# A change to a kernel

A Trainium2 kernel in raw Bass. Each change is traced through the code before it is run; then its result is given, and at the end why.

## The inputs

From the reference program:

~~~python
D_MODEL = 1024
BATCH = 1
SEQ = 256
DEPTH = 1
GRID_W = 64
NA_HEADS = 8
NA_HEAD_DIM = 64
NA_WIN_ROWS_MAX = 8
NA_WIN_COLS = 16
NA_WIDTH = NA_HEADS * NA_HEAD_DIM
MLA_HEADS = 8
MLA_Q_RANK = 256
MLA_KV_RANK = 128
MLA_NOPE_DIM = 64
MLA_ROPE_DIM = 32
MLA_V_DIM = 64
MLA_QK_DIM = MLA_NOPE_DIM + MLA_ROPE_DIM
MLA_WIDTH = MLA_HEADS * MLA_V_DIM
ROPE_THETA = 10000.0
ATTN_BLOCK = 128
IN_SPLITS = (NA_WIDTH, NA_WIDTH, NA_WIDTH, MLA_Q_RANK, MLA_KV_RANK, MLA_ROPE_DIM, D_MODEL, D_MODEL)
IN_COLS = 3 * NA_WIDTH + MLA_Q_RANK + MLA_KV_RANK + MLA_ROPE_DIM + 2 * D_MODEL
N_EXPERTS = 64
TOP_K = 8
N_GROUPS = 8
TOPK_GROUPS = 4
EXPERT_FF = 256
SHARED_FF = 256
ROUTED_SCALE = 2.5
MOE_CHUNK = 128
EPS = 1e-6
NEG_BIG = -1e30
DEPTH_2 = 2
CTX_LEN = 256
CHUNK = 128
A_HEADS = 4
A_HEAD_DIM = 128
A_W = A_HEADS * A_HEAD_DIM
B_GROUPS = 4
B_GROUP_DIM = 128
B_W = B_GROUPS * B_GROUP_DIM
AB_IN = 3 * A_W + 2 * B_W
AB_OUT = A_W + B_W
C_HEADS = 16
C_KV_HEADS = 4
C_HEAD_DIM = 64
def setup_inputs(seed=0):
    out = dict(first_inputs(seed))
    for name, value in second_inputs(seed + 1).items():
        if name != "x":
            out[name + "_2"] = value
    return out
def setup_inputs(seed=0):
    import zlib
    import numpy as np
    out = dict(_drawn_inputs(seed))
    spreads = {}
    factors = {'g_norm1': 8.0,
     'g_na_q': 8.0,
     'g_na_k': 8.0,
     'na_rpb': 8.0,
     'g_q_lat': 8.0,
     'w_uq': 3.748,
     'g_kv_lat': 8.0,
     'g_mla_q': 8.0,
     'g_mla_k': 8.0,
     'ctx_2': 4.189,
     'norm_g_2': 7.477,
     'ada_b_2': 3.0,
     'v_norm_g_2': 8.0,
     'spatial_b_2': 8.0,
     'sink_logit_2': 8.0,
     'final_g_2': 2.884}
    for name, (base, spread) in spreads.items():
        noise = np.random.default_rng([zlib.crc32(name.encode()), seed]).standard_normal(out[name].shape)
        drawn = base * np.exp(spread * noise) if base else spread * noise
        out[name] = __import__('jax').numpy.asarray(drawn.astype(out[name].dtype))
    for name, factor in factors.items():
        out[name] = (out[name] * factor).astype(out[name].dtype)
    return out
~~~

## The kernel

This version passes the check below. Parts that the changes do not touch are left out, as marked.

~~~python
from contextlib import ExitStack
import numpy as np
import concourse.bass as bass
from concourse import mybir
ALU = mybir.AluOpType
ACT = mybir.ActivationFunctionType
F32 = mybir.dt.float32
BF16 = mybir.dt.bfloat16
I32 = mybir.dt.int32
U32 = mybir.dt.uint32
AXX = mybir.AxisListType.X
P = 128
D = 1024
KT = D // P
T = 256
TT = T // P
E = 64
# ... lines 18 to 21 left out
SLOTS = 64
# ... lines 23 to 30 left out
EPS = 1e-6
# ... lines 32 to 38 stand in the diff
                b2=48, vg=4, fg=8, ebias=64, sink=16, sb=512)
def offsets(widths):
    at, out = 0, {}
# ... lines 42 to 44 left out
    return out, at
# ... lines 46 to 52 stand in the diff
        sems = {}
        def S(name):
            if name not in sems:
# ... lines 56 to 68 stand in the diff
        ones = sb("ones", [P, P])
        rstd = sb("rstd", [P, 512])
# ... lines 71 to 79 left out
        def cc(name, a=0, b=None):
            src, at = (cs, C_AT) if name in C_AT else (cs2, C2_AT)
            lo, hi = at[name]
            return src[:, lo + a:(hi if b is None else lo + b)]
        def vv(name, a=0, b=None):
            lo, hi = V_AT[name]
            return ve[:, lo + a:(hi if b is None else lo + b)]
# ... lines 87 to 97 left out
        braw = ar(14336, 8 * RUN, 8, RUN)
# ... lines 99 to 104 left out
        small = pT[:, :, :].rearrange("p a b -> p (a b)")
        hbf = arena[:, 0:3072].bitcast(BF16).rearrange("p (q t d) -> p q t d", q=3, t=2)
        htok = ar(3072, 1024, 2, 512)
# ... lines 108 to 116 left out
        shg = ar(12352, 512, 2, 256)
        shu = ar(12864, 512, 2, 256)
        small2 = pr[:, :, :].rearrange("p a b -> p (a b)")
# ... lines 120 to 131 left out
        lg = small[:, 0:128].rearrange("p (a b) -> p a b", a=2)
# ... lines 133 to 142 left out
        pos1 = small[:, 1224:1352].rearrange("p (a b) -> p a b", a=2)
# ... lines 144 to 149 stand in the diff
        smt = ar(11264, 1024, 2, 512)
# ... lines 151 to 160 left out
        outT = ar(0, 2048, 8, 256)
# ... lines 162 to 166 left out
        def full(eng, name):
            b, n = place[name]
            eng.wait_ge(psum_full[b], n + 1)
        def done(eng, name):
            b, n = place[name]
            eng.wait_ge(psum_done[b], n + 1)
        def bk(name):
            return bank[place[name][0]]
        def emptied(ins, name):
            ins.then_inc(psum_done[place[name][0]], 1)
        slab_in = [S(f"slab_in{k}") for k in range(RING)]
        slabs = []
        slab_end = []
# ... lines 180 to 191 left out
        def probs(kind, h):
            if kind == "c":
# ... lines 194 to 199 stand in the diff
        PAIR_USE = ("gu_half", "gu_full", "d_full")
# ... lines 201 to 203 left out
        def _(pe):
            mmul = nc.tensor.matmul
            def open_group(name, b):
                if uses[b]:
                    pe.wait_ge(psum_done[b], uses[b])
                place[name] = (b, uses[b])
                uses[b] += 1
                return bank[b]
            def close_group(ins, name):
                ins.then_inc(psum_full[place[name][0]], 1)
# ... lines 214 to 219 left out
                return ring[:, n % RING, :], n
# ... lines 221 to 246 stand in the diff
                    if squared:
                        pe.wait_ge(S(squared), k + 1)
                    mm = mmul(o[:, 0:n_tok], ones[:], hT[:, k, 0:n_tok] if src is None else src(k),
                              start=(k == 0), stop=(k == tiles - 1))
                close_group(mm, name)
            def h_tile(name, k):
                pe.wait_ge(S(name), (2 if name in ("h3", "h4") else 1) * (k + 1))
            def t_tiles(tag, src, n_tiles, b, n_tok, ready=None):
                w, n = take_slab(src)
                w = w.rearrange("p (k c) -> p k c", k=8)
                for t in range(n_tiles):
                    name = (tag, t)
                    o = open_group(name, b[t % len(b)])
                    for k in range(KT):
                        if ready and t == 0:
                            h_tile(ready, k)
                        mm = mmul(o[:, 0:n_tok], w[:, k, t * P:(t + 1) * P], hT[:, k, 0:n_tok],
                                  start=(k == 0), stop=(k == KT - 1))
                    close_group(mm, name)
                slab_end[n] = name
# ... lines 267 to 279 left out
            def attention(kind):
# ... lines 281 to 323 left out
# ... lines 324 to 329 stand in the diff
                    turn(2 * i + 1)
                    values(i)
# ... lines 332 to 343 stand in the diff
# ... lines 344 to 365 left out
            def gate_tiles(s):
                t_tiles(f"gt{s}", ("in", 8 + s), 2, [1, 2], 256)
# ... lines 368 to 374 stand in the diff
# ... lines 375 to 390 left out
            for t in range(2):
# ... lines 392 to 398 stand in the diff
                close_group(mmul(o[0:96, :], cs[0:96, C_AT["perm96"][0]:C_AT["perm96"][1]],
# ... lines 400 to 402 left out
# ... lines 403 to 421 stand in the diff
                wa, na = take_slab(("pna", half))
                wb, nb = take_slab(("pmla", half))
                for t in range(4):
                    d = 4 * half + t
                    for tag, w, y0, b in (("pn", wa, 0, 0), ("pm", wb, 4, 1)):
# ... lines 427 to 430 left out
# ... lines 431 to 461 stand in the diff
            mmul(o[:, 64:128], ones[:], mask[:, 0, :], start=True, stop=False)
# ... lines 463 to 510 left out
                    mm = nc.tensor.transpose(bank[B_D][:, P * f:P * f + P], hid[:, P * f:P * f + P], cc("ident"))
                for t in range(TT):
                    mm = nc.tensor.transpose(bank[B_D][:, 2 * P + P * t:3 * P + P * t], selg[:, t, :], cc("ident"))
# ... lines 514 to 551 left out
                    mm = nc.tensor.transpose(o[:, P * k:P * k + P], acc[:, g // 2, at:at + P], cc("ident"))
# ... lines 553 to 624 left out
        def _(sp):
            def load(n):
                slot = n % RING
                src = slabs[n]
# ... lines 629 to 635 stand in the diff
                load(n)
            def pair_slabs(m, experts):
                for j in range(PER_E):
# ... lines 639 to 641 left out
                    else:
                        sp.wait_ge(S(PAIR_USE[j]), m)
                    for u in range(UN):
                        sp.dma_start(ring[:, (exp0 + UN * j + u) % RING, :], exp_d[experts[u], j]).then_inc(S(f"item_in{u}{j}"), 16)
# ... lines 646 to 658 left out
            for n in range(exp0 + RING, len(slabs)):
                if n < after + RING:
                    sp.wait_ge(S(PAIR_USE[(n - exp0 - RING) // UN]), more + PAIRS)
# ... lines 662 to 665 left out
        def _(pool):
            g = nc.gpsimd
            g.memset(silc[:], 0.0).then_inc(S("silc_zero"), 1)
# ... lines 669 to 675 stand in the diff
                    pool.wait_ge(S("rope_tab"), 1)
                    for gg in range(4):
                        full(pool, ("qsw", gg))
                        for hh in range(2):
# ... lines 680 to 687 stand in the diff
                    r = braw[:, h, :]
# ... lines 689 to 691 left out
                    g.tensor_tensor(bmask[:, h % 2, 256 * t:256 * t + 256].rearrange("p (a b) -> p a b", a=4),
                                    rev, mb, ALU.add).then_inc(S("bias_made"), 1)
            pool.wait_ge(S("x1"), 1)
            pool.dma_start(cs2, consts2_d).then_inc(S("const2_in"), 16)
            pool.dma_start(spat, spat_d).then_inc(S("const2_in"), 16)
        @block.scalar
        def _(act):
            a = nc.scalar
            steps = [0]
            def link(ins):
                steps[0] += 1
                ins.then_inc(S("act_step"), 1)
# ... lines 704 to 739 stand in the diff
                        n = k * (cols // 256) + s
# ... lines 741 to 747 left out
            for s in range(4):
                for t in range(2):
# ... lines 750 to 753 left out
                    a.activation(sqt[:, j % 2, 0:256], bk((f"qk{s}", t))[:, 0:256], ACT.Square).then_inc(S("sq_qk"), 1)
# ... lines 755 to 759 left out
            for t in range(2):
                full(act, ("ql", t))
                full(act, ("qkn", 6 + t))
                a.activation(sqt[:, t, 0:256], bk(("ql", t))[:, 0:256], ACT.Square).then_inc(S("sq_ql"), 1)
                emptied(a.copy(lat[:, t, :], bk(("ql", t))[:, 0:256]), ("ql", t))
            full(act, "kvl")
            a.activation(sqt[:, 0, 256:512], bk("kvl")[:, 0:256], ACT.Square).then_inc(S("sq_kvl"), 1)
            emptied(a.copy(lat[:, 2, :], bk("kvl")[:, 0:256]), "kvl")
            full(act, "krot")
# ... lines 769 to 785 stand in the diff
            for gg in range(4):
                full(act, ("uk", gg))
                emptied(a.copy(km[0:64, 2 * gg:2 * gg + 2, :].rearrange("p a b -> p (a b)"), bk(("uk", gg))[0:64, :]), ("uk", gg))
# ... lines 789 to 795 stand in the diff
                if gg >= 2:
# ... lines 797 to 809 stand in the diff
                    for h in (2 * i, 2 * i + 1):
                        act.wait_ge(S(kind + "_negmax"), h + 1)
# ... lines 812 to 815 left out
                        for t in range(TT):
                            o = probs(kind, h)[:, nk * t:nk * t + nk]
                            src = bk((kind, "s", h))[:, 256 * t:256 * t + 256] if kind == "mla" else o
# ... lines 819 to 821 left out
                        if kind == "mla":
# ... lines 823 to 830 stand in the diff
                            emptied(a.copy(pT[:, h % 2, 512 * j:512 * j + 512], bk((kind, "t", h, j))[:, :]), (kind, "t", h, j))
            attention("na")
# ... lines 833 to 848 stand in the diff
            def gathered(n, u):
                act.wait_ge(S("g_full"), n + 1)
                a.copy(xg[:, u, :], bank[B_G][:, :]).then_inc(S("xg_copied"), 1)
            def pair(m):
                act.wait_ge(S("gu_full"), m + 1)
                a.activation(sgt, bank[B_GU][:, 0:FF], ACT.Silu).then_inc(S("silu_made"), 1)
# ... lines 855 to 858 left out
                a.copy(yo[:, 512:1024], bank[B_D + 1][:, :]).then_inc(S("y_copied"), 1)
# ... lines 860 to 911 left out
            for k in range(KT):
                act.wait_ge(S("y_out"), k + 1)
                act.dma_start(out_d[:, k, :], outT[:, k, :]).then_inc(S("stored_out"), 16)
            act.wait_ge(S("stored_out"), 16 * KT)
        @block.vector
        def _(dve):
# ... lines 918 to 924 left out
            def signal(name):
                signals[0] += 1
# ... lines 927 to 941 stand in the diff
# ... lines 942 to 944 left out
                link(v.reciprocal(dst[0:parts, 0:cols], dst[0:parts, 0:cols]))
# ... lines 946 to 956 stand in the diff
            link(v.tensor_scalar(an, pf, cc("invf")[0:96, :], None, ALU.mult))
# ... lines 958 to 969 left out
# ... lines 970 to 979 stand in the diff
# ... lines 980 to 1007 left out
            def normalise(kind, h, nk):
                mx = att[:, h % 4, :]
                link(v.reciprocal(mx[:, 4:6], mx[:, 4:6]))
                for t in range(TT):
                    o = probs(kind, h)[:, nk * t:nk * t + nk]
                    last = v.tensor_scalar(o, o, mx[:, 4 + t:5 + t], None, ALU.mult)
                last.then_inc(S(kind + "_probs"), 1)
# ... lines 1015 to 1026 stand in the diff
                rs = bc(rope_s[0:96, :], [0, 2], [1, 256])
# ... lines 1028 to 1034 left out
                v.tensor_tensor(q, q, t2, ALU.add).then_inc(S("m_in"), 1)
# ... lines 1036 to 1074 left out
                emptied(v.scalar_tensor_tensor(out=probs("na", h), in0=bk(("na", "s", h))[:, :], scalar=0.125,
                                               in1=bmask[:, h % 2, :], op0=ALU.mult, op1=ALU.add), ("na", "s", h))
                done(dve, ("na", "s", h))
                link(v.tensor_reduce(att[:, h % 4, 0:2], probs("na", h).rearrange("p (a b) -> p a b", a=2), AXX, ALU.max))
# ... lines 1079 to 1081 left out
            for i in range(4):
                for h in (2 * i, 2 * i + 1):
                    dve.wait_ge(S("na_exp"), h + 1)
                    normalise("na", h, 256)
# ... lines 1086 to 1092 stand in the diff
            def mla_scores(h):
                full(dve, ("mla", "s", h))
                link(v.tensor_reduce(att[:, h % 4, 0:2], bk(("mla", "s", h))[:, :].rearrange("p (a b) -> p a b", a=2), AXX, ALU.max))
# ... lines 1096 to 1098 left out
            for i in range(4):
                for h in (2 * i, 2 * i + 1):
                    done(dve, ("mla", "s", h))
                    normalise("mla", h, 256)
# ... lines 1103 to 1114 stand in the diff
                t1, t2 = sqt[:, d % 2, 0:256], sqt[:, d % 2, 256:512]
                emptied(v.tensor_tensor(t1, bk(("pn", d))[:, 0:256], sgate[:, d, :], ALU.mult), ("pn", d))
                emptied(v.tensor_tensor(t2, bk(("pm", d))[:, 0:256], sgate[:, 8 + d, :], ALU.mult), ("pm", d))
                done(dve, ("pn", d))
# ... lines 1119 to 1126 stand in the diff
            done(dve, ("wo", 6))
            done(dve, ("wo", 7))
            signal("x1")
# ... lines 1130 to 1137 stand in the diff
                    last = v.max(m8[:, t, g, :], sel[:, t, 8 * g:8 * g + 8])
# ... lines 1139 to 1147 left out
                last = v.tensor_tensor(cmpb[:, t], cmpb[:, t], cc("gtri").rearrange("p (a b) -> p a b", a=8), ALU.mult)
# ... lines 1149 to 1156 left out
            for t in range(TT):
                last = v.max(top[:, t, :], sel[:, t, :])
            link(last)
            for t in range(TT):
# ... lines 1161 to 1166 stand in the diff
            link(v.tensor_reduce(den[:, 2:4], gatx[:, :, 0:64], AXX, ALU.add))
            link(v.reciprocal(den[:, 2:4], den[:, 2:4]))
            for t in range(TT):
                last = v.tensor_scalar(gatx[:, t, 0:64], gatx[:, t, 0:64], den[:, 2 + t:3 + t], 2.5, ALU.mult, ALU.mult)
            link(last)
# ... lines 1172 to 1183 stand in the diff
                emptied(v.tensor_tensor(shu[:, t, :], bk(("shu", t))[:, 0:256], shg[:, t, :], ALU.mult), ("shu", t))
# ... lines 1185 to 1198 left out
                    last = v.tensor_scalar(selb[:, u, t, :], cc("iota"), posx[:, t, bass.ds(code, 1)], None, ALU.is_equal)
# ... lines 1200 to 1202 left out
                    last = v.tensor_scalar(selg[:, t, SLOTS * u:SLOTS * u + SLOTS], cc("iota"), posx[:, t, bass.ds(code, 1)],
                                           gatx[:, t, bass.ds(code, 1)], ALU.is_equal, ALU.mult)
# ... lines 1205 to 1259 left out
            for g in range(4):
                t, hf = g // 2, g % 2
                full(dve, ("ac", g))
                for k in range(4):
                    d = 4 * hf + k
                    last = residual(None, d, P * t, P * t + P, mod1[:, 40 + d:41 + d], src=bk(("ac", g))[:, P * k:P * k + P])
# ... lines 1266 to 1268 left out
            def gains(layer):
# ... lines 1270 to 1276 stand in the diff
            scale_tiles("h3", 512, lambda k, s: gs[:, k, s:s + 1])
# ... lines 1278 to 1286 left out
            for t in range(4):
                v.tensor_scalar(vtok[:, t, :], vtok[:, t, :], bn[:, t, 12:13], bn[:, t, 13:14],
                                ALU.subtract, ALU.mult).then_inc(S("v_norm"), 1)
# ... lines 1290 to 1361 left out
# ... lines 1362 to 1368 stand in the diff
# ... lines 1369 to 1372 left out
def shape_constants():
    c, c2 = np.zeros((P, C_W), np.float64), np.zeros((P, C2_W), np.float64)
    def put(name, a):
        to, (lo, hi) = (c, C_AT[name]) if name in C_AT else (c2, C2_AT[name])
        a = np.asarray(a, np.float64)
# ... lines 1378 to 1384 stand in the diff
# ... lines 1385 to 1394 left out
    put("iota", np.tile(np.arange(SLOTS), (P, 1)))
# ... lines 1396 to 1419 left out
def kernel(**inputs):
# ... lines 1421 to 1429 left out
    c2 = np.stack([cols(x["c_2"][0]), cols(x["c_ctx_2"])], 2).reshape(P, 16)
    vec = dict(c=cols(x["c"][0]), c2=c2, b_ada=cols(x["b_ada"][0]), g1=cols(x["g_norm1"][0]),
# ... lines 1432 to 1434 left out
               fg=cols(x["final_g_2"]), ebias=rows(x["e_bias"][0]), sb=rows(x["spatial_b_2"][0]))
# ... lines 1436 to 1442 stand in the diff
# ... lines 1443 to 1460 left out
    stream = np.concatenate([part[k] for k in SLAB_COUNTS], 0)
    gu = np.stack([x["w_exp_gate"][0], x["w_exp_up"][0]], 2).reshape(E, 2, 4, P, 2 * FF)
    gu = gu.transpose(0, 1, 3, 2, 4).reshape(E, 2, P, SLAB)
    dn = x["w_exp_down"][0].reshape(E, 2, P, D).transpose(0, 2, 1, 3).reshape(E, 1, P, SLAB)
# ... lines 1465 to 1471 stand in the diff
    arrays = {k: np.ascontiguousarray(v) for k, v in arrays.items()}
# ... lines 1473 to 1478 stand in the diff
~~~

## The check

Each version is built for the chip and then run in the instruction-level simulator with its race detector on. The run must end, and the outputs must be finite and agree with the reference within bounds. A version can fail by a data race, a semaphore race, a deadlock, NaN or inf, wrong values, a read of memory that it has not written, or a refusal by the build. The simulator fills memory that was never written with NaN and refuses most reads of bytes that still belong to an earlier tile.

## Change 1, to the kernel above

~~~diff
--- before.py
+++ after.py
@@ -32,7 +32,7 @@
 NEG = -1e30
 TWO_PI = 2 * np.pi
 RUN = 5 * 31 + 64
-C_WIDTHS = dict(fold=2, ident=P, bones=P, perm96=96, tri=P, iota=SLOTS, namask=64, invf=1, gtri=64,
+C_WIDTHS = dict(fold=32, fold64=64, ident=P, bones=P, perm96=96, tri=P, iota=SLOTS, namask=64, invf=1, gtri=64,
                 codes=(ROUNDS - 1) * E)
 C2_WIDTHS = dict(perm128=P, dft_c=256, dft_l=4 * 256, cos2=256, sin2=256, wmask=2 * 512)
 V_WIDTHS = dict(c=8, c2=16, b_ada=48, g1=8, gq=1, gk=1, gql=2, gkv=1, gmq=1, gmk=1, g2=8, ng2=16,
@@ -46,7 +46,7 @@
 C_AT, C_W = offsets(C_WIDTHS)
 C2_AT, C2_W = offsets(C2_WIDTHS)
 V_AT, V_W = offsets(V_WIDTHS)
-def build(nc, xT_d, consts_d, consts2_d, vecs_d, pos_d, rpb_d, spat_d, router_d, slabs_d, exp_d, out_d):
+def build(nc, x_d, ctx_d, consts_d, consts2_d, vecs_d, pos_d, rpb_d, spat_d, router_d, slabs_d, exp_d, out_d):
     with ExitStack() as ctx:
         def sb(name, shape, dt=F32):
             return ctx.enter_context(nc.sbuf_tensor(name, shape, dt))
@@ -56,13 +56,13 @@
                 sems[name] = ctx.enter_context(nc.semaphore(name))
             return sems[name]
         ring = sb("ring", [P, RING, SLAB])
-        xT = sb("resid", [P, KT, 2 * T])
+        xT = sb("resid", [P, 2, KT, T])
         hT = sb("hT", [P, KT, 2 * T])
         cs = sb("cs", [P, C_W])
         ve = sb("ve", [P, V_W])
-        silc = sb("silc", [P, 8, 32])
-        silc2 = sb("silc2", [P, 8, 32])
-        quarters = sb("quarters", [P, 2, 256])
+        silc = sb("silc", [P, 8, 47])
+        silc2 = sb("silc2", [P, 8, 54])
+        quarters = sb("quarters", [P, 256])
         mod1 = sb("mod1", [P, 48])
         mod2 = sb("mod2", [P, 48, 2])
         gs = sb("gs", [P, 8, 2])
@@ -144,6 +144,8 @@
         den = small[:, 1480:1484]
         wr = sb("wr", [P, 8, 64])
         mark = sb("mark", [1, 32])
+        mark2 = sb("mark2", [1, 1])
+        rtS = small2[:, 1600:1856]
         zT = ar(0, 8192, 16, 512)
         vtok = ar(8192, 2048, 4, 512)
         fa = ar(10240, 1024, 2, 512)
@@ -194,6 +196,11 @@
                 return ar(9216 + 1024 * (h % 4), 1024)
             return pr[:, (h % 4) // 2, 512 * (h % 2):512 * (h % 2) + 512]
         GATE_FILL = [("ada1", j) for j in range(8, 24)]
+        ADA_BATCHES = [("ada1", 0, 8), ("ada1", 8, 16), ("ada2", 0, 12), ("ada2", 12, 12)]
+        def ada_batch(which, j):
+            for n, (w, lo, count) in enumerate(ADA_BATCHES):
+                if w == which and lo <= j < lo + count:
+                    return n, j - lo
         FILL = {(kind, i): [("ada2", 3 * (4 * n + i) + j) for j in range(3)]
                 for n, kind in enumerate(("na", "mla")) for i in range(4)}
         B_G, B_GU, B_D = 4, 5, 6
@@ -221,26 +228,31 @@
             def ada_slab(which, j):
                 w, n = take_slab((which, j))
                 w = w.rearrange("p (k c) -> p k c", k=8)
-                name = (which, j, "quarters")
-                o = open_group(name, 6)
+                batch, r = ada_batch(which, j)
+                first, last = r == 0, r == ADA_BATCHES[batch][2] - 1
+                if first:
+                    open_group((batch, "quarters"), 6)
+                o = bk((batch, "quarters"))
+                at = 15 - r if which == "ada1" else 22 - 2 * r
                 for kk in range(2):
                     for g in range(4):
-                        mm = mmul(o[32 * g:32 * g + 32, 0:256], (silc if which == "ada1" else silc2)[:, 4 * kk + g, :],
-                                  w[:, 4 * kk + g, :], start=(kk == 0), stop=(kk == 1))
-                close_group(mm, name)
-                slab_end[n] = name
-                if ada_prev:
-                    ada_fold(*ada_prev.pop())
-                ada_prev.append((which, j))
-            ada_prev = []
-            def ada_fold(which, j):
-                done(pe, (which, j, "quarters"))
-                o = open_group((which, j), 7)
-                width = 1 if which == "ada1" else 2
+                        mm = mmul(o[32 * g:32 * g + 32, 0:256], (silc if which == "ada1" else silc2)[:, 4 * kk + g, at:at + 32],
+                                  w[:, 4 * kk + g, :], start=first and kk == 0, stop=last and kk == 1)
+                    if kk == 1:
+                        if last:
+                            close_group(mm, (batch, "quarters"))
+                            slab_end[n] = (batch, "quarters")
+                        else:
+                            ada_reads[0] += 1
+                            mm.then_inc(S("ada_read"), 1)
+                            slab_end[n] = ("ada_read", ada_reads[0])
+            ada_reads = [0]
+            def ada_fold(batch):
+                done(pe, (batch, "quarters"))
+                o = open_group((batch, "columns"), 7)
                 for t in range(2):
-                    mm = mmul(o[:, t * width:(t + 1) * width], quarters[:, j % 2, t * P:(t + 1) * P], cc("fold", 0, width),
-                              start=True, stop=True)
-                close_group(mm, (which, j))
+                    mm = mmul(o[:, 32 * t:32 * t + 32], quarters[:, t * P:(t + 1) * P], cc("fold"), start=True, stop=True)
+                close_group(mm, (batch, "columns"))
             def rms_sums(name, b, n_tok, tiles=KT, src=None, squared=None):
                 o = open_group(name, b)
                 for k in range(tiles):
@@ -324,6 +336,8 @@
                 for i in range(n_heads // 2):
                     if 2 * i + 2 < n_heads:
                         scores(i + 1)
+                    if kind in ("na", "mla") and i == 0:
+                        ada_fold(1 if kind == "na" else 2)
                     for f in FILL.get((kind, i), []):
                         ada_slab(*f)
                     turn(2 * i)
@@ -332,12 +346,10 @@
             pe.wait_ge(S("ones_set"), 1)
             rms_sums("sum1", 0, 256, squared="sq1")
             pe.wait_ge(S("silu_c"), 1)
-            pe.wait_ge(S("const_in"), 48)
             for j in range(8):
                 ada_slab("ada1", j)
-            ada_fold(*ada_prev.pop())
-            pe.wait_ge(S("ones_set"), 1)
-            pe.wait_ge(S("const_in"), 48)
+            pe.wait_ge(S("const_in"), 32)
+            ada_fold(0)
             for s in range(4):
                 t_tiles(f"qk{s}", ("in", s), 2, [1, 2], 256, ready="h1" if s == 0 else None)
                 for t in range(2):
@@ -368,7 +380,6 @@
                 for f in GATE_FILL[2 * s:2 * s + 2]:
                     ada_slab(*f)
             gate_tiles(0)
-            gate_tiles(1)
             pe.wait_ge(S("qln"), 2)
             w, n = take_slab(("uq", 0))
             w = w[:, 0:1536].rearrange("p (k c) -> p k c", k=2)
@@ -392,7 +403,7 @@
                 o = open_group(("uv", t), 1 + t % 2)
                 close_group(mmul(o[:, :], lat[:, 2, t * P:(t + 1) * P], w[:, 512:1024], start=True, stop=True), ("uv", t))
             slab_end[n] = ("uv", 1)
-            gate_tiles(2)
+            gate_tiles(1)
             for g in range(4):
                 done(pe, ("uq", g))
                 o = open_group(("qsw", g), 1 + g % 2)
@@ -403,19 +414,18 @@
             o = open_group("ksw", 3)
             close_group(mmul(o[0:96, 0:256], cs[0:96, C_AT["perm96"][0]:C_AT["perm96"][1]], lat[0:96, 3, :],
                              start=True, stop=True), "ksw")
+            gate_tiles(2)
             gate_tiles(3)
-            gate_tiles(4)
             for g in range(8):
                 pe.wait_ge(S("sq_m"), g + 1)
                 o = open_group(("msum", g), 1 + g % 2)
                 close_group(mmul(o[0:96, :], ones[0:96, 0:96], sqt[0:96, g % 2, :], start=True, stop=True), ("msum", g))
-            for s in range(5, 8):
+            for s in range(4, 8):
                 gate_tiles(s)
-            ada_fold(*ada_prev.pop())
             pe.wait_ge(S("qk_ready"), 8)
             attention("na")
             attention("mla")
-            ada_fold(*ada_prev.pop())
+            ada_fold(3)
             done(pe, ("na", "o", 3))
             done(pe, ("mla", "o", 3))
             for half in range(2):
@@ -431,31 +441,48 @@
                         close_group(mm, (tag, d))
                 slab_end[na] = slab_end[nb] = ("pm", d)
             pe.wait_ge(S("merged"), 8)
+            o2sum = open_group("sum2", 0)
+            def sum2(k):
+                pe.wait_ge(S("sq2"), k + 1)
+                return mmul(o2sum[:, 0:256], ones[:], hT[:, k, 0:256], start=(k == 0), stop=(k == KT - 1))
             for s in range(4):
                 w, n = take_slab(("out", s))
                 w = w.rearrange("p (k c) -> p k c", k=8)
                 for t in range(2):
-                    o = open_group(("wo", 2 * s + t), 4 + t)
+                    d = 2 * s + t
+                    o = open_group(("wo", d), 4 + t)
                     for k in range(KT):
                         mm = mmul(o[:, 0:256], w[:, k, t * P:(t + 1) * P], merged[:, k, :], start=(k == 0), stop=(k == KT - 1))
-                    close_group(mm, ("wo", 2 * s + t))
+                    close_group(mm, ("wo", d))
+                    if d:
+                        sum2(d - 1)
                 slab_end[n] = ("wo", 2 * s + 1)
-            rms_sums("sum2", 0, 256, squared="sq2")
+            close_group(sum2(KT - 1), "sum2")
+            pe.wait_ge(S("router_in"), 16)
+            o = open_group("rtT", 6)
+            for k in range(KT):
+                h_tile("h2", k)
+                lo = 64 * (k % 2)
+                mm = mmul(o[lo:lo + 64, 0:256], wr[:, k, :], hT[:, k, 0:256], start=(k < 2), stop=(k >= KT - 2))
+            close_group(mm, "rtT")
+            for g in range(2):
+                o = open_group(("tk", g), 1 + g)
+                for k in range(4):
+                    mm = nc.tensor.transpose(o[:, P * k:P * k + P], hT[:, 4 * g + k, 0:P], cc("ident"))
+                close_group(mm, ("tk", g))
+            done(pe, "rtT")
+            o = open_group("rt", 7)
             for t in range(TT):
-                o = open_group(("rt", t), 6)
-                for k in range(KT):
-                    if t == 0:
-                        h_tile("h2", k)
-                    mm = mmul(o[:, 0:64], hT[:, k, t * P:(t + 1) * P], wr[:, k, :], start=(k == 0), stop=(k == KT - 1))
-                close_group(mm, ("rt", t))
-            for g in range(4):
-                o = open_group(("tk", g), 1 + g % 2)
+                mm = mmul(o[:, 64 * t:64 * t + 64], rtS[:, t * P:(t + 1) * P], cc("fold64"), start=True, stop=True)
+            close_group(mm, "rt")
+            for g in range(2, 4):
+                o = open_group(("tk", g), 3 + g % 2)
                 for k in range(4):
                     mm = nc.tensor.transpose(o[:, P * k:P * k + P],
                                              hT[:, 4 * (g % 2) + k, (g // 2) * P:(g // 2) * P + P], cc("ident"))
                 close_group(mm, ("tk", g))
-            t_tiles("shg", ("shg", 0), 2, [3, 4], 256)
-            t_tiles("shu", ("shu", 0), 2, [3, 4], 256)
+            t_tiles("shg", ("shg", 0), 2, [0, 5], 256)
+            t_tiles("shu", ("shu", 0), 2, [0, 5], 256)
             pe.wait_ge(S("mask"), 1)
             o = open_group("pos", 7)
             mmul(o[:, 0:64], cc("tri"), mask[:, 0, :], start=True, stop=True)
@@ -629,7 +656,11 @@
                 w = slabs_d[slabs_at[src[0]] + src[1]]
                 sp.dma_start(ring[:, slot, :], w).then_inc(slab_in[slot], 16)
             def slab_read(n):
-                full(sp, slab_end[n])
+                if slab_end[n][0] == "ada_read":
+                    sp.wait_ge(S("ada_read"), slab_end[n][1])
+                else:
+                    full(sp, slab_end[n])
+            sp.dma_start(xT[:, 0, :, :], x_d).then_inc(S("x_in"), 16)
             for n in range(exp0):
                 if n >= RING:
                     slab_read(n - RING)
@@ -669,7 +700,7 @@
             g.memset(silc2[:], 0.0).then_inc(S("silc_zero"), 1)
             g.memset(ones[:], 1.0).then_inc(S("ones_set"), 1)
             g.memset(lat[0:64, 3, :], 0.0).then_inc(S("kr_zero"), 1)
-            pool.wait_ge(S("const_in"), 48)
+            pool.wait_ge(S("const_in"), 32)
             pool.wait_ge(S("bias_in"), 32)
             for h in range(8):
                 if h == 2:
@@ -680,8 +711,6 @@
                             v = qm[0:96, 2 * gg + hh, :]
                             last = g.tensor_tensor(v, v, rope_c[0:96, :], ALU.mult)
                         last.then_inc(S("q_cos"), 1)
-                    done(pool, GATE_FILL[-1])
-                    g.tensor_tensor(mod1[:, 16:48], mod1[:, 16:48], vv("b_ada", 16, 48), ALU.add).then_inc(S("mod1_made"), 1)
                 if h >= 2:
                     done(pool, ("na", "s", h - 2))
                 for t in range(TT):
@@ -704,36 +733,34 @@
                 act.wait_ge(S("act_step"), steps[0])
             act.dma_start(ve[:], vecs_d).then_inc(S("vec_in"), 16)
             act.dma_start(cs[:], consts_d).then_inc(S("const_in"), 16)
-            act.dma_start(xT[:, :, 0:T], xT_d[:, :, 0:T]).then_inc(S("x_in"), 16)
             act.dma_start(stat[0:96, 0:256].bitcast(I32), pos_d).then_inc(S("const_in"), 16)
-            act.dma_start(wr[:], router_d).then_inc(S("const_in"), 16)
-            for r in range(2):
-                src = bass.AP(rpb_d.tensor, (5 - r) * 31 - 48, [[1, 64], [15 * 31, 8], [1, RUN]])
-                act.dma_start(braw[64 * r:64 * r + 64, :, :], src).then_inc(S("bias_in"), 16)
             act.wait_ge(S("vec_in"), 16)
             act.wait_ge(S("silc_zero"), 2)
-            a.activation(silc[:, :, 0], vv("c"), ACT.Silu)
-            a.activation(silc2[:, :, 0:2], vv("c2").rearrange("p (a b) -> p a b", a=8), ACT.Silu).then_inc(S("silu_c"), 1)
+            a.activation(silc[:, :, 15], vv("c"), ACT.Silu)
+            a.activation(silc2[:, :, 22:24], vv("c2").rearrange("p (a b) -> p a b", a=8), ACT.Silu).then_inc(S("silu_c"), 1)
             act.wait_ge(S("x_in"), 16)
             for k in range(KT):
-                a.activation(hT[:, k, 0:256], xT[:, k, 0:256], ACT.Square).then_inc(S("sq1"), 1)
-            def ada_quarters(which, j):
-                name = (which, j, "quarters")
-                full(act, name)
-                emptied(a.copy(quarters[:, j % 2, :], bk(name)[:, 0:256]), name)
-            def ada_columns(which, j):
-                full(act, (which, j))
-                emptied(a.copy(mod1[:, 2 * j:2 * j + 2], bk((which, j))[:, 0:2]), (which, j))
+                a.activation(hT[:, k, 0:256], xT[:, 0, k, :], ACT.Square).then_inc(S("sq1"), 1)
+            def ada_quarters(batch):
+                full(act, (batch, "quarters"))
+                if batch:
+                    full(act, (batch - 1, "columns"))
+                emptied(a.copy(quarters[:], bk((batch, "quarters"))[:, 0:256]), (batch, "quarters"))
             def root(n, src, tag, cols, parts=P):
                 act.wait_ge(S(tag + "_ms"), n)
                 a.activation(src[0:parts, 0:cols], src[0:parts, 0:cols], ACT.Sqrt).then_inc(S(tag + "_rt"), 1)
             root(1, rstd, "n1", 256)
-            for j in range(8):
-                ada_quarters("ada1", j)
+            ada_quarters(0)
+            for r in range(2):
+                src = bass.AP(rpb_d.tensor, (5 - r) * 31 - 48, [[1, 64], [15 * 31, 8], [1, RUN]])
+                act.dma_start(braw[64 * r:64 * r + 64, :, :], src).then_inc(S("bias_in"), 16)
+            act.dma_start(wr[:], router_d).then_inc(S("router_in"), 16)
             def squares(tag, cols, residual):
                 for k in range(KT):
                     done(act, residual(k))
-                    a.activation(hT[:, k, 0:cols], xT[:, k, 0:cols], ACT.Square).then_inc(S(tag), 1)
+                    sets = cols // T
+                    a.activation(hT[:, k, 0:cols].rearrange("p (a b) -> p a b", a=sets), xT[:, 0:sets, k, :],
+                                 ACT.Square).then_inc(S(tag), 1)
             def shifts(tag, cols, shift):
                 for k in range(KT):
                     for s in range(cols // 256):
@@ -769,17 +796,12 @@
             emptied(a.copy(lat[64:96, 3, :], bk("krot")[64:96, 0:256]), "krot")
             root(1, stat, "lt", 512)
             root(1, pr[:, :, :].rearrange("p a b -> p (a b)"), "qk", 2048)
-            act.dma_start(xT[:, :, T:2 * T], xT_d[:, :, T:2 * T]).then_inc(S("ctx_in"), 16)
+            act.dma_start(xT[:, 1, :, :], ctx_d).then_inc(S("ctx_in"), 16)
             def gate_tiles(s):
                 for t in range(2):
                     full(act, (f"gt{s}", t))
                     emptied(a.activation(sgate[:, 2 * s + t, :], bk((f"gt{s}", t))[:, 0:256], ACT.Sigmoid), (f"gt{s}", t))
-                for f in (2 * s, 2 * s + 1):
-                    ada_quarters(*GATE_FILL[f])
-                    if f:
-                        ada_columns(*GATE_FILL[f - 1])
             gate_tiles(0)
-            gate_tiles(1)
             for gg in range(4):
                 full(act, ("uq", gg))
                 emptied(a.copy(qm[0:96, 2 * gg:2 * gg + 2, :].rearrange("p a b -> p (a b)"), bk(("uq", gg))[0:96, :]), ("uq", gg))
@@ -789,7 +811,7 @@
             for t in range(2):
                 full(act, ("uv", t))
                 emptied(a.copy(vm[:, t, :], bk(("uv", t))[:, :]), ("uv", t))
-            for s in (2, 3, 4):
+            for s in (1, 2, 3):
                 gate_tiles(s)
             for gg in range(8):
                 act.wait_ge(S("m_in"), gg + 1)
@@ -797,13 +819,12 @@
                     full(act, ("msum", gg - 2))
                 v = (qm if gg < 4 else km)[0:96, 2 * (gg % 4):2 * (gg % 4) + 2, :].rearrange("p a b -> p (a b)")
                 a.activation(sqt[0:96, gg % 2, :], v, ACT.Square).then_inc(S("sq_m"), 1)
-            gate_tiles(5)
             act.wait_ge(S("mq_ms"), 1)
             a.activation(varq, varq, ACT.Sqrt).then_inc(S("mq_rt"), 1)
             root(1, pT[:, :, :].rearrange("p a b -> p (a b)"), "mk", 2048, 96)
-            gate_tiles(6)
-            gate_tiles(7)
-            ada_columns(*GATE_FILL[-1])
+            for s in (4, 5, 6, 7):
+                gate_tiles(s)
+            ada_quarters(1)
             def attention(kind):
                 n_heads, _, nk = KINDS[kind]
                 for i in range(n_heads // 2):
@@ -823,8 +844,8 @@
                             emptied(ins, (kind, "s", h))
                         else:
                             ins.then_inc(S(kind + "_exp"), 1)
-                    for f in FILL.get((kind, i), []):
-                        ada_quarters(*f)
+                    if kind in ("na", "mla") and i == 3:
+                        ada_quarters(2 if kind == "na" else 3)
                     for h in (2 * i, 2 * i + 1):
                         for j in range(nk // 256):
                             full(act, (kind, "t", h, j))
@@ -833,16 +854,26 @@
             attention("mla")
             squares("sq2", 256, lambda k: ("wo", k))
             root(1, rstd, "n2", 256)
+            a.activation(mark2[0:1, 0:1], mark2[0:1, 0:1], ACT.Sigmoid)
             shifts("h2", 256, lambda k, s: mod1[:, 24 + k:25 + k])
-            for t in range(TT):
-                full(act, ("rt", t))
-                emptied(a.activation(lg[:, t, :], bk(("rt", t))[:, 0:64], ACT.Sigmoid), ("rt", t))
-            for gg in range(4):
-                w0, t = 512 * (gg % 2), gg // 2
+            full(act, "rtT")
+            emptied(a.copy(rtS, bk("rtT")[:, 0:256]), "rtT")
+            def first_part(gg):
                 full(act, ("tk", gg))
-                a.copy(hbf[:, 0, t, w0:w0 + 512], bk(("tk", gg))[:, :]).then_inc(S("part_a"), 1)
+                a.copy(hbf[:, 0, gg // 2, 512 * (gg % 2):512 * (gg % 2) + 512], bk(("tk", gg))[:, :]).then_inc(S("part_a"), 1)
+            def second_part(gg):
                 act.wait_ge(S("rest_a"), gg + 1)
-                a.copy(hbf[:, 1, t, w0:w0 + 512], htok[:, gg % 2, :]).then_inc(S("part_b"), 1)
+                a.copy(hbf[:, 1, gg // 2, 512 * (gg % 2):512 * (gg % 2) + 512], htok[:, gg % 2, :]).then_inc(S("part_b"), 1)
+            first_part(0)
+            first_part(1)
+            full(act, "rt")
+            emptied(a.activation(small[:, 0:128], bk("rt")[:, 0:128], ACT.Sigmoid), "rt")
+            second_part(0)
+            second_part(1)
+            first_part(2)
+            first_part(3)
+            second_part(2)
+            second_part(3)
             for t in range(2):
                 full(act, ("shg", t))
                 emptied(a.activation(shg[:, t, :], bk(("shg", t))[:, 0:256], ACT.Silu), ("shg", t))
@@ -927,15 +958,21 @@
                 v.tensor_copy(mark[0:1, signals[0]:signals[0] + 1], mark[0:1, 0:1]).then_inc(S(name), 1)
             def bc(ap, *dims):
                 return bass.AP(ap.tensor, ap.offset, [list(ap.ap[0])] + [list(d) for d in dims])
-            def ada(which, j):
-                full(dve, (which, j))
-                o = bk((which, j))
+            def ada(batch):
+                which, lo, count = ADA_BATCHES[batch]
+                full(dve, (batch, "columns"))
+                o = bk((batch, "columns"))
                 if which == "ada1":
-                    emptied(v.tensor_tensor(mod1[:, 2 * j:2 * j + 2], o[:, 0:2], vv("b_ada", 2 * j, 2 * j + 2), ALU.add), (which, j))
+                    m = mod1[:, 2 * lo:2 * lo + 2 * count].rearrange("p (a b) -> p a b", b=2)
+                    b = vv("b_ada", 2 * lo, 2 * lo + 2 * count).rearrange("p (a b) -> p a b", b=2)
+                    emptied(v.tensor_tensor(m, bc(o[:, :], [1, count], [32, 2]), b, ALU.add), (batch, "columns"))
                 else:
-                    b = vv("b2", 2 * j, 2 * j + 2)
-                    emptied(v.tensor_tensor(mod2[:, 2 * j:2 * j + 2, :], o[:, 0:4].rearrange("p (a b) -> p a b", a=2),
-                                            bc(b, [1, 2], [0, 2]), ALU.add), (which, j))
+                    for t in range(2):
+                        m = mod2[:, 2 * lo:2 * lo + 2 * count, :].rearrange("p (a b) c -> p a b c", b=2)[:, :, t, :]
+                        b = vv("b2", 2 * lo + t, 2 * lo + t + 1)
+                        last = v.tensor_tensor(m, bc(o[:, 32 * t:32 * t + 32], [2, count], [1, 2]),
+                                               bc(b, [2, count], [0, 2]), ALU.add)
+                    emptied(last, (batch, "columns"))
             def rms(tag, name, width, cols, dst, parts=P):
                 full(dve, name)
                 emptied(v.tensor_scalar(dst[0:parts, 0:cols], bk(name)[0:parts, 0:cols], 1.0 / width, EPS, ALU.mult, ALU.add), name)
@@ -946,11 +983,11 @@
             def scale_tiles(tag, cols, gain):
                 for k in range(KT):
                     for s in range(cols // 256):
-                        v.scalar_tensor_tensor(out=hT[:, k, 256 * s:256 * s + 256], in0=xT[:, k, 256 * s:256 * s + 256],
+                        v.scalar_tensor_tensor(out=hT[:, k, 256 * s:256 * s + 256], in0=xT[:, s, k, :],
                                                scalar=gain(k, s), in1=rstd[:, 256 * s:256 * s + 256],
                                                op0=ALU.mult, op1=ALU.mult).then_inc(S(tag + "_scaled"), 1)
             link(v.memset(mark[:], 0.0))
-            dve.wait_ge(S("const_in"), 48)
+            dve.wait_ge(S("const_in"), 32)
             pf, an, tn = pr[0:96, 0, 0:256], pr[0:96, 0, 256:512], pr[0:96, 0, 512:768]
             sn, co = sqt[0:96, 0, 0:256], sqt[0:96, 1, 0:256]
             link(v.tensor_copy(pf, stat[0:96, 0:256].bitcast(I32)))
@@ -970,10 +1007,8 @@
             link(v.tensor_tensor(an, an, tn, ALU.add))
             v.tensor_scalar(co, an, LIM, -LIM, ALU.min, ALU.max).then_inc(S("angle"), 1)
             rms("n1", "sum1", D, 256, rstd)
-            for j in range(8):
-                ada("ada1", j)
-            done(dve, ("ada1", 6))
-            done(dve, ("ada1", 7))
+            ada(0)
+            done(dve, (0, "columns"))
             link(v.scalar_tensor_tensor(out=gs[:, :, 0], in0=mod1[:, 8:16], scalar=1.0, in1=vv("g1"), op0=ALU.add, op1=ALU.mult))
             scale_tiles("h1", 256, lambda k, s: gs[:, k, 0:1])
             for j in range(8):
@@ -1015,12 +1050,6 @@
             def pair_out(kind, i, dst):
                 full(dve, (kind, "o", i))
                 emptied(v.tensor_copy(dst, bk((kind, "o", i))[:, 0:256]), (kind, "o", i))
-            ada_prev = [None]
-            def ada_folds(key):
-                for f in FILL[key]:
-                    if ada_prev[0]:
-                        ada(*ada_prev[0])
-                    ada_prev[0] = f
             for gg in range(4):
                 full(dve, ("qsw", gg))
                 t2 = pT[0:96, gg % 2, 0:512]
@@ -1086,7 +1115,8 @@
                 if i < 3:
                     na_scores(2 * i + 2)
                     na_scores(2 * i + 3)
-                ada_folds(("na", i))
+                if i == 0:
+                    ada(1)
                 if i >= 1:
                     pair_out("na", i - 1, yT[:, i - 1, :])
             pair_out("na", 3, yT[:, 3, :])
@@ -1103,12 +1133,13 @@
                 if i < 3:
                     mla_scores(2 * i + 2)
                     mla_scores(2 * i + 3)
-                ada_folds(("mla", i))
+                if i == 0:
+                    ada(2)
                 if i >= 1:
                     pair_out("mla", i - 1, yT[:, 4 + i - 1, :])
-            ada(*ada_prev[0])
+            ada(3)
             pair_out("mla", 3, yT[:, 7, :])
-            dve.wait_ge(S("mod1_made"), 1)
+            done(dve, (1, "columns"))
             for d in range(8):
                 full(dve, ("pn", d))
                 full(dve, ("pm", d))
@@ -1119,8 +1150,9 @@
                 done(dve, ("pm", d))
                 v.tensor_tensor(merged[:, d, :], t1, t2, ALU.add).then_inc(S("merged"), 1)
             def residual(name, d, lo, hi, gate, src=None):
-                return v.scalar_tensor_tensor(out=xT[:, d, lo:hi], in0=bk(name)[:, lo:hi] if src is None else src, scalar=gate,
-                                              in1=xT[:, d, lo:hi], op0=ALU.mult, op1=ALU.add)
+                at = xT[:, lo // T, d, lo % T:lo % T + hi - lo]
+                return v.scalar_tensor_tensor(out=at, in0=bk(name)[:, lo:hi] if src is None else src, scalar=gate,
+                                              in1=at, op0=ALU.mult, op1=ALU.add)
             for d in range(8):
                 full(dve, ("wo", d))
                 emptied(residual(("wo", d), d, 0, 256, mod1[:, 16 + d:17 + d]), ("wo", d))
@@ -1130,8 +1162,17 @@
             link(v.scalar_tensor_tensor(out=gs[:, :, 0], in0=mod1[:, 32:40], scalar=1.0, in1=vv("g2"), op0=ALU.add, op1=ALU.mult))
             rms("n2", "sum2", D, 256, rstd)
             scale_tiles("h2", 256, lambda k, s: gs[:, k, 0:1])
-            for t in range(TT):
-                done(dve, ("rt", t))
+            def rest_of(gg):
+                dve.wait_ge(S("part_a"), gg + 1)
+                v.tensor_tensor(htok[:, gg % 2, :], bk(("tk", gg))[:, :], hbf[:, 0, gg // 2, 512 * (gg % 2):512 * (gg % 2) + 512],
+                                ALU.subtract).then_inc(S("rest_a"), 1)
+            def third_part(gg):
+                dve.wait_ge(S("part_b"), gg + 1)
+                at = hbf[:, :, gg // 2, 512 * (gg % 2):512 * (gg % 2) + 512]
+                emptied(v.tensor_tensor(at[:, 2, :], htok[:, gg % 2, :], at[:, 1, :], ALU.subtract), ("tk", gg))
+            rest_of(0)
+            rest_of(1)
+            done(dve, "rt")
             link(v.tensor_tensor(sel, lg, bc(vv("ebias"), [0, 2], [1, 64]), ALU.add))
             for t in range(TT):
                 for g in range(GROUPS):
@@ -1161,6 +1202,12 @@
                 last = v.match_replace(out=rep[:, t, :], in_to_replace=top[:, t, :], in_values=sel[:, t, :], imm_value=-3e38)
             link(last)
             v.tensor_tensor(mask, rep, sel, ALU.not_equal).then_inc(S("mask"), 1)
+            for gg in range(2):
+                third_part(gg)
+                done(dve, ("tk", gg))
+                rest_of(gg + 2)
+            third_part(2)
+            third_part(3)
             dve.wait_ge(S("mask"), 1)
             link(v.memset(gatx, 0.0))
             link(v.tensor_tensor(gatx[:, :, 0:64], lg, mask, ALU.mult))
@@ -1172,12 +1219,6 @@
             for t in range(TT):
                 v.tensor_copy(gatx[:, t, E:NONE].rearrange("p (a b) -> p a b", a=ROUNDS - 1), bc(gatx[:, t, 0:64], [0, ROUNDS - 1], [1, 64]))
             v.memset(yo[:, 0:256], 0.0).then_inc(S("zeros"), 1)
-            for gg in range(4):
-                w0, t = 512 * (gg % 2), gg // 2
-                dve.wait_ge(S("part_a"), gg + 1)
-                v.tensor_tensor(htok[:, gg % 2, :], bk(("tk", gg))[:, :], hbf[:, 0, t, w0:w0 + 512], ALU.subtract).then_inc(S("rest_a"), 1)
-                dve.wait_ge(S("part_b"), gg + 1)
-                emptied(v.tensor_tensor(hbf[:, 2, t, w0:w0 + 512], htok[:, gg % 2, :], hbf[:, 1, t, w0:w0 + 512], ALU.subtract), ("tk", gg))
             for t in range(2):
                 full(dve, ("shu", t))
                 done(dve, ("shg", t))
@@ -1270,7 +1311,8 @@
                 g = vv("ng2", 8 * layer, 8 * layer + 8)
                 link(v.scalar_tensor_tensor(out=gs[:, :, :], in0=mod2[:, 24 * layer + 8:24 * layer + 16, :], scalar=1.0,
                                             in1=bc(g, [1, 8], [0, 2]), op0=ALU.add, op1=ALU.mult))
-            done(dve, ("ada2", 23))
+            done(dve, (2, "columns"))
+            done(dve, (3, "columns"))
             dve.wait_ge(S("const2_in"), 32)
             gains(0)
             rms("n3", "sum3", D, 512, rstd)
@@ -1362,7 +1404,7 @@
             done(dve, ("oc", 7))
             rms("n5", "sum5", D, 256, rstd)
             for k in range(KT):
-                v.scalar_tensor_tensor(out=outT[:, k, :], in0=xT[:, k, 0:256], scalar=vv("fg", k, k + 1), in1=rstd[:, 0:256],
+                v.scalar_tensor_tensor(out=outT[:, k, :], in0=xT[:, 0, k, :], scalar=vv("fg", k, k + 1), in1=rstd[:, 0:256],
                                        op0=ALU.mult, op1=ALU.mult).then_inc(S("y_out"), 1)
 SLAB_COUNTS = dict(ada1=24, ada2=24, uq=1, ukv=1, pna=2, pmla=2, out=4, shg=1, shu=1, shd=1, ab=10, oab=4, cin=10, oc=4)
 SLAB_COUNTS["in"] = 16
@@ -1378,7 +1420,8 @@
         to[:a.shape[0], lo:hi] = a.reshape(a.shape[0], -1)
     i = np.arange(P)
     put("ident", np.eye(P))
-    put("fold", np.stack([i % 32 == 0, i % 32 == 1], 1))
+    put("fold", (i[:, None] % 32) == np.arange(32)[None, :])
+    put("fold64", (i[:, None] % 64) == np.arange(64)[None, :])
     put("bones", (i[:, None] // 64) == (i[None, :] // 64))
     m = np.zeros((96, 96))
     for r in range(16):
@@ -1436,7 +1479,7 @@
     order = np.array([8 * (j // 8) + 4 * (j % 2) + (j % 8) // 2 for j in range(16)])
     vec["sink"] = rows(x["sink_logit_2"][0][order])
     vecs = np.concatenate([vec[k] for k in V_WIDTHS], 1)
-    xT = np.concatenate([x["x"][0], x["ctx_2"][0]], 0).reshape(512, 8, P).transpose(2, 1, 0)
+    by_feature = lambda a: a.reshape(T, 8, P).transpose(2, 1, 0)
     def slab8(w):
         return w.reshape(8, P, -1, 256).transpose(2, 1, 0, 3).reshape(-1, P, SLAB)
     def slabk(w, k):
@@ -1465,7 +1508,7 @@
     experts = np.concatenate([gu, dn], 1)
     consts, consts2 = shape_constants()
     arrays = dict(
-        xT=xT, consts=consts, consts2=consts2, vecs=vecs, positions=np.broadcast_to(x["positions"], (96, T)),
+        x=by_feature(x["x"][0]), ctx=by_feature(x["ctx_2"][0]), consts=consts, consts2=consts2, vecs=vecs, positions=np.broadcast_to(x["positions"], (96, T)),
         rpb=x["na_rpb"][0][:, :, ::-1],
         spatial=x["spatial_w_2"][0].transpose(2, 0, 1), router=x["w_router"][0].reshape(8, P, E).transpose(1, 0, 2),
         stream=stream, experts=experts)
@@ -1473,6 +1516,6 @@
     nc = bacc.Bacc("TRN2", target_bir_lowering=False, num_devices=1)
     t = {k: nc.dram_tensor(k, v.shape, mybir.dt.from_np(v.dtype), kind="ExternalInput").ap() for k, v in arrays.items()}
     out = nc.dram_tensor("out", (P, KT, T), F32, kind="ExternalOutput").ap()
-    build(nc, t["xT"], t["consts"], t["consts2"], t["vecs"], t["positions"], t["rpb"], t["spatial"], t["router"], t["stream"], t["experts"], out)
+    build(nc, t["x"], t["ctx"], t["consts"], t["consts2"], t["vecs"], t["positions"], t["rpb"], t["spatial"], t["router"], t["stream"], t["experts"], out)
     r = run(nc, [arrays], core_ids=[0])
     return np.ascontiguousarray(r.results[0]["out"].transpose(2, 1, 0)).reshape(1, T, D)
~~~

### Trace

1. Hunks in order.
- Constants: `fold` grows from 2 to 32 columns, and `fold64` is new.
- `build` takes `x_d, ctx_d`.
- `xT` becomes `[P, 2, KT, T]`, silc 47 wide, silc2 54 wide, quarters `[P, 256]`.
- New names: `mark2`, `rtS`, `ADA_BATCHES`.
- PE: `ada_slab` accumulates a batch in bank 6, with new semaphore `ada_read`; `ada_fold(batch)` uses bank 7.
- PE: gate tiles are reordered and sum2 is interleaved with wo. Router: rtT in bank 6, rt in 7; tk in 1, 2, 3, 4; shg/shu in 0, 5.
- SP: x load, and `slab_read` gains a branch.
- Pool: `const_in` drops to 32 and the mod1 addition is gone.
- ACT: loads move, batched quarters, a `mark2` activation, split parts.
- DVE: batched `ada`, `rest_of`/`third_part`, new xT indices.
- Host: `by_feature`, `fold`, `fold64`.

2. Do the stationary slices stay inside silc? `at = 15 - r` with `at:at + 32`: r=0 gives 15:47, r=7 gives 8:40, r=15 gives 0:32. The value is in column 15, so it lands in row r of each quadrant. For silc2, `22 - 2 * r`: r=0 gives 22:54, r=11 gives 0:32, and values in 22:24 land in rows 2r, 2r+1. All fit, and the remaining columns are zero from the memsets awaited by `silc_zero` 2.

3. Does the long accumulation keep its sums? `start=first and kk == 0` fires once per quadrant at r=0. The Trainium skill's PSUM page gives a clear per bank and 32-partition quadrant, so the four starts do not disturb one another. Later slabs add zeros to other rows. Bank 6 stays open from gate_tiles(0) to gate_tiles(7), then from na fill 0 to 3. Printed groups in those spans use banks 1, 2 and 3. The attention bank choices are left out, so nothing more can be said there.

4. Ring reuse: for a non-final slab, `mm.then_inc(S("ada_read"), 1)` follows g=3 of kk=1, and SP waits for that count. Only PE increments it, and matmuls complete in order. First slab 1, seventh slab 7; the eighth uses the full of `(0, "quarters")`. Batch 1 starts at 8. Counts and `slab_end` agree.

5. Fold values: `fold[i, c]` is 1 for i%32 == c, so columns 32t+r hold the two 128-blocks. DVE reads `[1, count], [32, 2]` against mod1 as (j, t), which matches. For ada2 it reads 32t + 2a + c with bias step 2, also matching. Batch 1 fills mod1 16:48 with bias included, replacing the Pool addition; its wait `mod1_made` is gone from DVE too, with `done(dve, (1, "columns"))` instead.

6. Could the batch handshakes lock?
- Batch 0: ACT copies quarters after the full, PE folds after done, DVE adds.
- Batch 1: ACT `ada_quarters(1)` waits on batch 0 columns, long since full. PE folds at na i=0 after scores(1), and DVE reaches `ada(1)` after na_scores(3), which needs scores already issued.
- Batch 2: ACT copies at na i=3 after exp, and PE issues those slabs before turn(6). PE folds at mla i=0.
- Batch 3: ACT copies at mla i=3 after batch 2 columns, and PE folds after attention.
No cycle. The `full(act, (batch - 1, "columns"))` wait also protects the single quarters buffer from overwrite.

7. Gate order: PE runs gate 0, uq/uk/uv, gate 1, qsw, ksw, gates 2, 3, msum, gates 4 to 7. ACT runs gate 0, the copies, gates 1, 2, 3, squares, roots, gates 4 to 7. Gate 2 needs qsw 2 and 3 emptied by DVE, whose q_cos comes from Pool at h=2, after bias loads that ACT issued earlier. That closes. The `const_in` total is now 16+16=32, and every printed wait asks 32; wr has its own `router_in`, which PE awaits at 16.

8. xT layout: SP writes set 0 and ACT waits `x_in` before squaring. `residual` with lo=128 gives set 0, tokens 128:256. A 512-wide call would run past the set's 256 tokens, but mod2 gates are per set; those calls are left out. `squares` with cols=512 reads `xT[:, 0:2, k, :]`, shaped `[P, 2, 256]` like its output. Consistent.

9. sum2: bank 0 opens before wo 0. `sum2(d - 1)` runs after wo d is issued and waits sq2 d, which needs wo d-1 emptied by DVE. d=1 waits for 1, the final for 8. No circular wait.

10. Router: even k go to partitions 0:64, odd to 64:128, starts at k=0, 1 and stops at 6, 7. `fold64` then adds the halves with tokens as output rows, in bank 7 columns 0:128. `rtS` is written by ACT before `done(pe, "rtT")`. Its neighbours in small2 are left out.

11. Parts: ACT runs first 0, first 1, rt, second 0, second 1, first 2, first 3, second 2, second 3. DVE runs rest 0, rest 1, routing, third 0, rest 2, third 1, rest 3, third 2, third 3. `rest_of(2)` overwrites htok slot 0 only after third 0 waited part_b 1 and `done(dve, ("tk", gg))`. Transposes use four separate banks, so PE never needs DVE midway. ACT and DVE take turns on each bank through `part_a`. No hang or collision is seen. The expert code's waits on banks 4 and 5 are left out, but shu leaves DVE after every third part, so waiting on shu would cover tk.

12. New name `mark2`: who writes it before its first read? It is declared by `mark2 = sb("mark2", [1, 1])`, four bytes of its own. The sole use is `a.activation(mark2[0:1, 0:1], mark2[0:1, 0:1], ACT.Sigmoid)`, which reads it as input. Could the DVE memset cover it? That line is `link(v.memset(mark[:], 0.0))`, a different tensor. Pool's memsets take silc, silc2, ones and lat. The name is new with this diff, so a line outside the diff cannot initialise it, and no hunk does. ACT therefore reads an SBUF word that nobody wrote, which the simulator holds as NaN.

13. Does it matter that the result is unused? The activation only brings the sigmoid table in early; nothing reads `mark2` again, so outputs stay correct. The read itself still happens on every schedule, after root n2, and the check names a read of unwritten memory as a failure. A NaN result also appears in `mark2`.

14. Weighing: batching, folds, router split and handshakes hold in the printed lines. The unwritten `mark2` input is certain on every schedule and is met before the router. The forecast is a refusal for reading never-written memory; NaN reported on the way is the nearest alternative, and a pass remains possible only if such a dead read is tolerated.

Verdict before the run: it reads memory that it has not written, or goes out of bounds (chance of passing: 14 in 100).

### Result

The version read memory that it had not written, or went out of bounds.

~~~text
RuntimeError: Attempt to read data for sbuf tensor mark2 (id: 26) accessed memory that's uninitialized
~~~

## Trying a fix

Step 12 found this fault. The message's "sbuf tensor mark2" is the `[1, 1]` tensor that the early `ACT.Sigmoid` takes as its input; id 26 is the tool's own number. The input has to be written memory, and `ones` is, once `ones_set` is awaited.

~~~diff
--- before.py
+++ after.py
@@ -855,5 +855,6 @@
             squares("sq2", 256, lambda k: ("wo", k))
             root(1, rstd, "n2", 256)
-            a.activation(mark2[0:1, 0:1], mark2[0:1, 0:1], ACT.Sigmoid)
+            act.wait_ge(S("ones_set"), 1)
+            a.activation(mark2[0:1, 0:1], ones[0:1, 0:1], ACT.Sigmoid)
             shifts("h2", 256, lambda k, s: mod1[:, 24 + k:25 + k])
             full(act, "rtT")
~~~

The activation now reads a word that Pool set to 1.0, ordered by a semaphore whose single increment is long past, and only writes `mark2`. No semaphore, tensor or count is added, and no printed line overwrites `ones`. The main risk is a second fault after this point, in the split parts, the placement of `rtS` or the left-out users of the new `xT` layout, which the first run may never have reached. Chance of passing: 77 in 100.

The patched version passed the check.

The run confirms that the read of `mark2` was the only fault the check found in this build; the patched version was not run on a chip. The patch cures the read and keeps the early sigmoid. The added wait for `ones_set` is already implied: ACT's first root follows `sum1`, which PE issues after its own wait for `ones_set`. It gives up no part of the change, and no other printed place needs mending.

## Why change 1 failed

The rule that decides the case is the check's own statement: a version can fail by a read of memory that it has not written, and here it does although the value is not used. Before the change no such activation existed, and the similar dummy copy on DVE reads `mark` only after its memset.

On a chip the old line would compute a sigmoid of a leftover word and store it where no printed line reads it, so only the check objects.

The trace in hindsight. Steps 12 and 13 decided it, and both hold: the first looked for a writer of the new name, and the second separated the unused result from the read itself. The message shows the refused read alone, so the run does not bear out the NaN result in `mark2` that step 13 adds. The attention bank choices (step 3), the neighbours of `rtS` (step 10) and the expert code's waits (step 11) rested on left-out lines. The patched version keeps the batches, folds, `ada_read` counts and transpose handshakes and passed, so the simulator found no fault in them. That settles nothing about a chip.

To carry over. When a change makes any instruction read a new tensor, find the write of those bytes that comes before the read, even if the result is discarded. A similar name that is cleared elsewhere, such as `mark` beside `mark2`, does not count.
